# A change to a kernel

A Trainium2 kernel in raw Bass. Each change is traced through the code before it is run; then its result is given, and at the end why.

## The inputs

From the reference program:

~~~python
D_MODEL = 1024
BATCH = 1
SEQ = 128
DEPTH = 1
DEC_BATCH = 1
DEC_SEQ = 1024
PAST_LEN = 128
GRID_W = 64
GLA_HEADS = 4
GLA_KEY = D_MODEL // 2
GLA_VAL = D_MODEL
GLA_DK = GLA_KEY // GLA_HEADS
GLA_DV = GLA_VAL // GLA_HEADS
GATE_RANK = 16
GLA_TAU = 16.0
GLA_CHUNK = 64
S5_WIDTH = D_MODEL
S5_GROUP = 16
S5_GROUPS = S5_WIDTH // S5_GROUP
S5_STATE = 64
S5_CHUNK = 128
LRU_WIDTH = 3 * D_MODEL // 2
LRU_BLOCK = 128
LRU_BLOCKS = LRU_WIDTH // LRU_BLOCK
LRU_CONV = 4
LRU_C = 8.0
MLP_HIDDEN = 4 * D_MODEL
ALPHA = (2.0 * DEPTH) ** 0.25
BETA = (8.0 * DEPTH) ** -0.25
IN_WIDTHS = (GLA_KEY, GLA_KEY, GLA_VAL, GLA_VAL, 2 * GATE_RANK, S5_WIDTH, LRU_WIDTH, LRU_WIDTH, 3 * D_MODEL)
IN_COLS = sum(IN_WIDTHS)
kernel_name = "hybrid_gla_s5_rglru_flow_step"
F32 = jnp.float32
~~~

The reference program's inputs, by name, type and shape:

~~~text
x_prompt: float32 [1, 128, 1024]
x_sample: float32 [1, 1024, 1024]
state_gla: float32 [1, 1, 2, 4, 128, 256]
state_s5_re: float32 [1, 1, 2, 64, 64]
state_s5_im: float32 [1, 1, 2, 64, 64]
state_lru: float32 [1, 1, 2, 1536]
c: float32 [1, 1024]
c_ctx: float32 [1024]
w_ada: float32 [1, 1024, 6144]
b_ada: float32 [1, 6144]
w_in: float32 [1, 1024, 10272]
gla_w_gate: float32 [1, 2, 16, 512]
gla_b_gate: float32 [1, 2, 512]
gla_norm_g: float32 [1, 1024]
s5_lam_re: float32 [1, 2, 64, 64]
s5_lam_im: float32 [1, 2, 64, 64]
s5_log_step: float32 [1, 2, 64]
s5_b_re: float32 [1, 64, 64, 16]
s5_b_im: float32 [1, 64, 64, 16]
s5_c_re: float32 [1, 64, 16, 64]
s5_c_im: float32 [1, 64, 16, 64]
s5_d: float32 [1, 1024]
s5_w_glu: float32 [1, 1024, 1024]
lru_conv_w: float32 [1, 4, 1536]
lru_conv_b: float32 [1, 1536]
lru_w_a: float32 [1, 2, 12, 128, 128]
lru_b_a: float32 [1, 2, 1536]
lru_w_i: float32 [1, 2, 12, 128, 128]
lru_b_i: float32 [1, 2, 1536]
lru_lam: float32 [1, 2, 1536]
w_br_gla: float32 [1, 1024, 1024]
w_br_s5: float32 [1, 1024, 1024]
w_br_lru: float32 [1, 1536, 1024]
w_out: float32 [1, 1024, 1024]
ln1_g: float32 [1, 1024]
ln1_b: float32 [1, 1024]
ln2_g: float32 [1, 1024]
ln2_b: float32 [1, 1024]
w_mlp_in: float32 [1, 1024, 4096]
w_mlp_out: float32 [1, 4096, 1024]
~~~

## The kernel

This version passes the check below. Parts that the changes do not touch are left out, as marked.

~~~python
from contextlib import ExitStack
import numpy as np
import concourse.bass as bass
from concourse import mybir
F32 = mybir.dt.float32
F32R = mybir.dt.float32r
I32 = mybir.dt.int32
ALU = mybir.AluOpType
ACT = mybir.ActivationFunctionType
P = 128
D = 1024
KD = D // P
TC = 128
TS = 1024
T = TC + TS
NB = 3
BW = T // NB
# ... lines 18 to 21 left out
HEADS = 4
DK = 128
# ... lines 24 to 28 left out
LBLK = 12
CONV = 4
LRU_C = 8.0
NMOD1 = 2 * KD
# ... lines 33 to 35 left out
LXS = TC + 5
XCW = LXW - CONV + 1
XCS = LXS - LXC
GROUPS = 64
S5P = 64
S5I = 16
SCH = 8
NCH = T // SCH
# ... lines 44 to 46 left out
HG = 4
NHG = HID // P // HG
UW = 1024
# ... lines 50 to 60 left out
    def __init__(self, eng, sem, i=0, per=0):
        self.eng, self.sem, self.base, self.per, self.n = eng, sem, i * per, per, 0
    def mark(self, ins):
        ins.then_inc(self.sem, 1)
        self.n += 1
# ... lines 66 to 80 left out
class Early:
    COLS = 4 * T + HEADS * DK + 4 * HEADS + NPAIR + T // 2 + 2 * UW
    def __init__(self, nc, ctx):
        def sb(name, shape, dt=F32):
            return ctx.enter_context(nc.sbuf_tensor(name, shape, dt))
        self.glr, self.q = sb("glr", [P, T]), sb("q", [P, T])
        self.wgate = sb("wgate", [P, HEADS, DK])
        self.params = sb("gla_params", [P, HEADS, 4])
        self.qd, self.ki = sb("qd0", [P, T]), sb("ki0", [P, T])
# ... lines 90 to 95 stand in the diff
        self.zero = ctx.enter_context(nc.sbuf_tensor("zero", [P, 1], F32))[:, 0:1]
        self.psum = ctx.enter_context(nc.psum_tensor("bank", [P, 8 * 512], F32))
        self.bank = [self.psum[:, i * 512:(i + 1) * 512] for i in range(8)]
        self.stage, self.sems = 1, []
    def weight_buffers(self, ctx):
        self.raw, self.hi, self.lo = ([ctx.enter_context(self.nc.sbuf_tensor(f"w{self.stage}_{part}{s}", [P, UW], dt)) for s in range(2)]
                                      for part, dt in (("raw", F32), ("hi", F32R), ("lo", F32R)))
    def sem(self, name):
        self.sems.append(self.nc.alloc_semaphore(name=f"stage{self.stage}_{name}"))
        return self.sems[-1]
    def end_stage(self):
        self.nc.clear_and_free_semaphores(self.sems)
        self.nc.all_engine_barrier()
        self.stage, self.sems = self.stage + 1, []
def low_parts(pool, lo, raw, hi):
    for x in range(0, UW, UW // 4):
        part = slice(x, x + UW // 4)
        ins = pool.tensor_tensor(lo[:, part], raw[:, part], hi[:, part].bitcast(F32), ALU.subtract)
    return ins
class Stream:
    def __init__(self, core, name):
        self.core = core
        self.raw, self.hi, self.lo = [r[:] for r in core.raw], core.hi, core.lo
        self.raw_in = [core.sem(f"{name}_raw_in{s}") for s in range(2)]
        self.hi_done = core.sem(f"{name}_hi_done")
        self.split_done = core.sem(f"{name}_split_done")
        self.proj_done = core.sem(f"{name}_proj_done")
        self.bank_free = [core.sem(f"{name}_bank_free{s}") for s in range(2)]
# ... lines 124 to 128 left out
    def load(self, sync, u, par, src, width=UW):
        sync.wait_ge(self.split_done, u + 1)
        sync.dma_start(self.raw[par][:, 0:width], src).then_inc(self.raw_in[par], 16)
    def split(self, pool, u, par, q, groups_before, width=UW, used=None):
        pool.wait_ge(self.raw_in[par], 16 * q + 16)
        if used is None:
            pool.wait_ge(self.proj_done, groups_before + PROJ0)
        else:
            pool.wait_ge(used[0], used[1])
        w = slice(0, width)
        pool.tensor_tensor(self.hi[par][:, w], self.raw[par][:, w], self.core.zero.to_broadcast([P, width]),
                           ALU.add).then_inc(self.hi_done, 1)
        pool.wait_ge(self.hi_done, u + 1)
        pool.tensor_tensor(self.lo[par][:, w], self.raw[par][:, w], self.hi[par][:, w].bitcast(F32),
                           ALU.subtract).then_inc(self.split_done, 1)
# ... lines 144 to 151 left out
    def project(self, pe, u, par, q, rhi, rlo, set_=None, nk=KD, k0=0, wait_split=True, start=True, stop=True,
                free=None):
# ... lines 154 to 168 left out
def modulate_and_lru(core, hhi, hlo, mod, lctx, gctx):
    nc, dram = core.nc, core.dram
    with ExitStack() as ctx:
        ctx.callback(core.end_stage)
        def sb(name, shape, dt=F32):
            return ctx.enter_context(nc.sbuf_tensor(name, shape, dt))
        def sem(name):
            return core.sem(name)
        NSR, NSC = 4, 5
        S = Stream(core, "lru")
        with ExitStack() as early:
            def tmp_sb(name, shape):
                return early.enter_context(nc.sbuf_tensor(name, shape, F32))
# ... lines 182 to 184 left out
            crow = tmp_sb("crow", [P, 2, D])
# ... lines 186 to 190 left out
        s5_lam = lctx.enter_context(nc.sbuf_tensor("lam", [P, 3, GROUPS], F32))
# ... lines 192 to 198 left out
        it = [sb(f"it{d}", [P, T]) for d in range(2)]
# ... lines 200 to 210 left out
        bada = sb("bada", [P, NMOD1])
# ... lines 212 to 225 left out
        cvec_in, small_in, crow_in, silu_done, row_used, col_used, pos_done, h_done, hi_done, lo_done = (
            sem(n) for n in ("cvec_in", "small_in", "crow_in", "silu_done", "row_used", "col_used", "pos_done", "h_done", "hi_done",
                             "lo_done"))
# ... lines 229 to 254 left out
                def load_row(m):
                    if m >= NSR:
                        sync.wait_ge(row_used, 2 * (m - NSR + 1))
                    sync.dma_start(wrow[m % NSR][:], dram["w_ada_rows"][m]).then_inc(wrow_in[m % NSR], 16)
# ... lines 259 to 678 left out
def gla(core, hhi, hlo, pre, lam):
    nc, dram = core.nc, core.dram
    with ExitStack() as ctx:
        ctx.callback(core.end_stage)
        def sb(name, shape, dt=F32):
            return ctx.enter_context(nc.sbuf_tensor(name, shape, dt))
        def sem(name):
            return core.sem(name)
        S = Stream(core, "gla")
# ... lines 688 to 721 left out
        y_out = [sem(f"y_out{b}") for b in range(NB)]
# ... lines 723 to 726 left out
        LAST = HEADS - 1
# ... lines 728 to 733 left out
        SLOT = [0, 1, 0, 2, 1]
# ... lines 735 to 807 left out
        def last_use(u):
            kind, h, w = UNITS[u]
            if kind == "v":
                key = ("value", h, 0, NPAIR - 1)
                return AT_STEP[key], item_mm, ITEM[key] + 1
            n = FIRST_BAND[UNITS[u]] + NB - 1
            return AT_STEP[n] if n >= PRE_BANDS else BEFORE, band_mm, n + 1
        USED = {u: last_use(max(x for x in range(u) if SLOT[x] == SLOT[u])) for u in range(5, len(SLOT))}
        USED[4] = (BEFORE, band_mm, FIRST_BAND["q", 0, 0] + NB)
# ... lines 817 to 837 left out
        with nc.Block() as block:
# ... lines 839 to 850 left out
                def load(u):
                    src = dram["gla_units"][u] if u < len(UNITS) else dram["s5_units"][u - len(UNITS)]
                    S.load(sync, u, u % 2, src)
# ... lines 854 to 1124 left out
            def _(dve):
# ... lines 1126 to 1296 left out
                normalise(LAST, 2)
                resonate(LAST, 4)
                resonate(LAST, 5)
G4 = 4
# ... lines 1301 to 1307 stand in the diff
        def sb(name, shape, dt=F32):
            return ctx.enter_context(nc.sbuf_tensor(name, shape, dt))
        def sem(name):
            return core.sem(name)
        H1, H2 = slice(0, S5P), slice(S5P, P)
        UNITS_U, UNITS_G = KD, 3 * KD
        UNITS = UNITS_U + UNITS_G
        BANDS_U = NB * UNITS_U
        LEAD = 8
        HELD = 2
        LAST = NBT
        RESET = (NCC, NCS)
        S = Stream(core, "s5")
        S.raw, S.hi, S.lo = S.raw[::-1], S.hi[::-1], S.lo[::-1]
# ... lines 1322 to 1328 left out
        fins = sb("s5_fins", [P, 2, GROUPS])
# ... lines 1330 to 1333 left out
        with ExitStack() as early:
            def tmp_sb(name, shape):
                return early.enter_context(nc.sbuf_tensor(name, shape, F32))
# ... lines 1337 to 1373 left out
        yb = [sb(f"yb{s}", [P, G4, NCH]) for s in range(2)]
        kst = [sb(f"kst{s}", [32, G4, KW]) for s in range(2)]
# ... lines 1376 to 1394 stand in the diff
            return bank[:, :, 0:2 * NCH].rearrange("p b (g c) -> p b g c", c=NCH)
# ... lines 1396 to 1419 left out
        with nc.Block() as block:
            @block.sync
            def _(sync):
# ... lines 1423 to 1485 left out
                for n in range(LAST + 1):
                    for u in units_from(n):
                        load_unit(u)
                    if n + 1 < NBT:
# ... lines 1490 to 1492 left out
                        if n >= 1:
                            sync.wait_ge(rot_done, n)
                        load_tab(n + 1)
                    if n < NBT:
                        sync.wait_ge(item_free, K_ITEM[n] + 1)
                        kd = dram["kd"][n * G4:(n + 1) * G4].rearrange("g j d i -> j g (d i)")
                        ks = kst[n % 2]
                        sync.dma_start(kd[:, :, SCH * S5I:(2 * SCH - 1) * S5I],
# ... lines 1501 to 1507 stand in the diff
                            dst = dram["y_d"][m * G4 * S5I:(m + 1) * G4 * S5I].rearrange("(g i) t c -> i g t c", i=S5I)[:, :, t, :]
                            sync.dma_start(dst, yb[m % 2][t * S5I:(t + 1) * S5I]).then_inc(y_out[m % 2], 16)
                    if n < NBT:
                        sync.wait_ge(kd_out, 32 * n + 32)
                        if n >= 2:
                            sync.wait_ge(item_done, Y_ITEM[n - 2] + 1 + 1)
# ... lines 1514 to 1524 stand in the diff
                st = Chain(pool, pool_s)
                def input_weights(n):
                    gs = slice(n * G4, (n + 1) * G4)
# ... lines 1528 to 1554 left out
                for n in range(LAST + 1):
# ... lines 1556 to 1559 left out
                    if n + 2 < NBT:
# ... lines 1561 to 1566 stand in the diff
                    u, b = divmod(n, NB)
                    par = u % 2
                    if b == 0:
                        pe.wait_ge(S.split_done, u + 3)
# ... lines 1571 to 1573 left out
                    cols = slice(b * BW, (b + 1) * BW)
# ... lines 1575 to 1579 left out
                    mm.then_inc(band_done, 1)
# ... lines 1581 to 1665 left out
            def _(act):
# ... lines 1667 to 1776 left out
                for n in range(LAST + 1):
                    for b in bands(n, 0):
                        evac_gate(b)
                    if n + 1 < NBT:
                        evac_t(n + 1)
                    for b in bands(n, 1):
# ... lines 1783 to 1788 stand in the diff
                            b_blocks(n + 1)
                    for b in bands(n, 2):
                        evac_gate(b)
                    if n + 1 < NBT:
                        decay(n + 1)
                    if n:
# ... lines 1795 to 1800 stand in the diff
                TT, TS_, STT = dve.tensor_tensor, dve.tensor_scalar, dve.scalar_tensor_tensor
                M, A_, SB = ALU.mult, ALU.add, ALU.subtract
                re, im = lam[:, 0, :], lam[:, 1, :]
# ... lines 1804 to 1964 left out
                def states(n):
# ... lines 1966 to 1985 left out
                    dve.sem_inc(scan_done, 1)
# ... lines 1987 to 1997 left out
                    dve.sem_inc(rot_done, 1)
                for n in range(NBT):
                    if n == 1:
# ... lines 2001 to 2007 stand in the diff
        def sb(name, shape, dt=F32):
            return ctx.enter_context(nc.sbuf_tensor(name, shape, dt))
# ... lines 2010 to 2024 stand in the diff
        crow, wrow = scr[:, 0:2 * D], scr[:, 2 * D:3 * D]
        junk = core.psum[:, 6 * 512:8 * 512]
        NLATE = 6 * KD - NMOD1
        dot, bada = sb("mrg_dot", [P, NLATE, 2]), sb("mrg_bada", [P, NLATE])
        crow_in, crow_silu, row_in, row_used, bada_in = (
            sem(n) for n in ("crow_in", "crow_silu", "row_in", "row_used", "bada_in"))
# ... lines 2031 to 2035 left out
        gt = [sb(f"gt{s}", [P, T]) for s in range(2)]
        (used, filled, hi_f, glu_done, dve_s, merged_done) = (
            sem(n) for n in ("used", "filled", "hi_f", "glu_done", "dve_s", "merged_done"))
        yin_in = [sem(f"yin_in{s}") for s in range(4)]
        y_out = [sem(f"y_out{s}") for s in range(2)]
        gt_in = [sem(f"gt_in{s}") for s in range(2)]
# ... lines 2042 to 2053 left out
        (ln_in, const_done, vis_mm, act_free, dve_free, mixed, pos_added, xs_done, mean_mm, cent_done, sq_done, qs_done, var_mm,
         rs_done, xh_done, t_done, h_hi, lo_done, xa_done, ahi_done, alo_done, out_done, sum_s, y_stored) = (
            sem(n) for n in ("ln_in", "const_done", "vis_mm", "act_free", "dve_free", "mixed", "pos_added", "xs_done", "mean_mm",
                             "cent_done", "sq_done", "qs_done", "var_mm", "rs_done", "xh_done", "t_done", "h_hi", "lo_done",
# ... lines 2058 to 2063 stand in the diff
        U0 = UNIT[OUT]
        OUT_UNITS = [(4, 0), (5, 1), (0, 2), (1, 3), (2, 4), (3, 5), (6, 0), (7, 1), (4, 0), (5, 1), (6, 0), (7, 1)]
        M0 = U0 + len(OUT_UNITS)
        UG = 2 * HG
        END = M0 + UG * NHG
        SLOT = {U0 + n: slot for n, (_, slot) in enumerate(OUT_UNITS)}
# ... lines 2070 to 2075 left out
        for b, order in enumerate(OUT_ORDER):
# ... lines 2077 to 2102 left out
        for u in range(M0 - 4, END):
            before = [w for w in range(U0, u) if SLOT[w] == SLOT[u]]
# ... lines 2105 to 2110 left out
        def source(u):
            if u < M0:
                return dram["w_out"][OUT_UNITS[u - U0][0]]
            return dram["mlp_units"][u - M0]
        def band_cols(b):
            return slice(b * BW, (b + 1) * BW)
# ... lines 2117 to 2159 stand in the diff
                lo, hi = (x.rearrange("p (c t) -> p c t", t=SCH) for x in (lo, hi))
            dve.tensor_tensor(lo, src, hi, ALU.subtract).then_inc(filled, 1)
        with nc.Block() as block:
            @block.sync
# ... lines 2164 to 2172 stand in the diff
                def lru_units(m):
# ... lines 2174 to 2205 stand in the diff
                    sync.wait_ge(filled, FILL[OUT] + m + 1)
                    sync.dma_start(x1[:, m, :], dram["x_t"][m]).then_inc(x_in[m], 16)
                load(U0)
                load(U0 + 1)
# ... lines 2210 to 2229 left out
                def store_y(b, k0, k1):
                    sync.dma_start(dram["y"].rearrange("k p t -> p k t")[:, k0:k1, band_cols(b)],
                                   x1[:, k0:k1, band_cols(b)]).then_inc(y_stored, 16)
# ... lines 2233 to 2240 left out
                sync.wait_ge(last_done, 2)
                store_y(NB - 1, KD - 2, KD)
                sync.wait_ge(y_stored, 32 * NB + 16)
            @block.gpsimd
            def _(pool):
# ... lines 2246 to 2263 stand in the diff
                for u in range(U0, END):
                    pool.wait_ge(S.hi_done, u + 1)
                    pool.tensor_tensor(WLO[SLOT[u]], S.raw[u % 2], WHI[SLOT[u]].bitcast(F32),
                                       ALU.subtract).then_inc(S.split_done, 1)
                for n in range(TAIL, len(VISITS)):
# ... lines 2269 to 2273 left out
                    if m == 1:
                        ins = pool.tensor_tensor(xs, x1[:, 0, band_cols(b)], xk, ALU.add)
                    elif m:
                        pool.wait_ge(tail_sum, (KD - 2) * b + m - 1)
                        ins = pool.tensor_tensor(xs, xs, xk, ALU.add)
                    if m:
                        ins.then_inc(tail_sum, 1)
            @block.tensor
            def _(pe):
# ... lines 2283 to 2372 left out
                mean(2 * NB - 1, NB - 1)
# ... lines 2374 to 2399 stand in the diff
                    for b in range(NB):
# ... lines 2401 to 2419 stand in the diff
                        act.wait_ge(used, USED0 + USED[OUT] - (8 if u == U0 else 0))
                    else:
                        before = [w for w in range(U0, u) if SLOT[w] == SLOT[u]]
                        done = LAST_USE[before[-1]] if before else AT["in", NHG - 1, HG - 1, NB - 1]
                        act.wait_ge(vis_mm, done + 1)
                    act.activation(WHI[SLOT[u]], S.raw[u % 2], ACT.Copy).then_inc(S.hi_done, 1)
# ... lines 2426 to 2468 left out
                def high(b, ks):
                    for k in ks:
# ... lines 2471 to 2474 left out
                        ins.then_inc(t_done, 1)
                    for k in ks:
                        act.wait_ge(t_done, KD * b + k + 1)
                        act.activation(yhi[:, k, band_cols(b)], sq[:, k, :], ACT.Copy).then_inc(h_hi, 1)
# ... lines 2479 to 2486 left out
                for m in range(KD):
                    if m == KD - 1:
                        unit_hi(U0)
                        unit_hi(U0 + 1)
# ... lines 2491 to 2497 stand in the diff
                unit_hi(U0 + 3)
# ... lines 2499 to 2544 left out
                    final(NB - 1, k)
# ... lines 2546 to 2568 stand in the diff
                    dve.wait_ge(row_in, 16 * a + 16)
                    for c in range(2):
                        dve.scalar_tensor_tensor(junk, wrow, 1.0, crow[:, c * D:(c + 1) * D], ALU.mult, ALU.mult,
                                                 accum_out=dot[:, a, c:c + 1]).then_inc(row_used, 1)
                        dve.wait_ge(row_used, 2 * a + c + 1)
                def modulation():
                    dve.wait_ge(bada_in, 16)
                    st(dve.tensor_tensor(mod[:, NMOD1:6 * KD, :], dot[:], bada[:].unsqueeze(2).to_broadcast([P, NLATE, 2]), ALU.add))
                    st(dve.tensor_scalar(mod[:, 4 * KD:5 * KD, :], mod[:, 4 * KD:5 * KD, :], 1.0, None, ALU.add))
                def norm_vectors():
# ... lines 2579 to 2583 left out
                    st(dve.tensor_tensor(bmod, bmod, mod[:, 3 * KD:4 * KD, :], ALU.add))
                    dve.sem_inc(ln_made, 1)
                def gated(ph, m):
# ... lines 2587 to 2593 stand in the diff
                        if ph == LRU:
                            ins = dve.tensor_tensor(dst, bk, g, ALU.mult)
                            ins.then_inc(S.bank_free[par], 1)
                        else:
                            st(dve.tensor_tensor(g, bk, g, ALU.mult))
                            dve.tensor_tensor(dst, dst, g, ALU.add).then_inc(S.bank_free[par], 1)
                    dve.wait_ge(S.bank_free[par], 3 * (4 * ph + m // 2) + 6)
# ... lines 2601 to 2631 stand in the diff
                def add_grid(n):
# ... lines 2633 to 2762 left out
                for k in range(KD - 2, KD):
                    dve.wait_ge(xh_done, KD * (2 * NB - 1) + k + 1)
                    xk = x1[:, k, band_cols(NB - 1)]
                    dve.tensor_scalar(xk, xk, lnp[:, 2, k:k + 1], lnp[:, 3, k:k + 1], ALU.mult, ALU.add).then_inc(last_done, 1)
def build(nc, dram):
# ... lines 2768 to 2773 stand in the diff
            core.weight_buffers(hctx)
            with ExitStack() as lctx:
# ... lines 2776 to 2785 stand in the diff
def tables():
    quarter = D // 4
# ... lines 2788 to 2796 left out
def layout(a):
    f = {n: np.asarray(v) for n, v in a.items()}
    cols = np.cumsum((0, 512, 512, 1024, 1024, 32, 1024, 1536, 1536, 3072))
    w_in = f["w_in"][0]
    part = [w_in[:, cols[n]:cols[n + 1]] for n in range(9)]
    q, k, v, r, glr, u, lx, ly, gates = part
# ... lines 2803 to 2845 left out
    for i in range(S5I):
        skip[:, i, :, i] = f["s5_d"][0].reshape(GROUPS * S5I // P, P // S5I, S5I)[:, :, i].T
# ... lines 2848 to 2857 stand in the diff
        return np.ascontiguousarray(vec.reshape(KD, P).T)
# ... lines 2859 to 2874 left out
    arrays, dram = {}, {}
    for name, a in layout(inputs).items():
        arrays[f"in_{name}"] = a
        dram[name] = nc.dram_tensor(f"in_{name}", a.shape, mybir.dt.from_np(a.dtype), kind="ExternalInput").ap()
    for name, shape in SCRATCH.items():
        dram[name] = nc.dram_tensor(f"mid_{name}", shape, F32, kind="Internal").ap()
    for name, shape in OUTPUTS.items():
        dram[name] = nc.dram_tensor(f"out_{name}", shape, F32, kind="ExternalOutput").ap()
# ... lines 2883 to 2889 left out
~~~

## The check

Each version is built for the chip and then run in the instruction-level simulator with its race detector on. The run must end, and the outputs must be finite and agree with the reference within bounds. A version can fail by a data race, a semaphore race, a deadlock, NaN or inf, wrong values, a read of memory that it has not written, or a refusal by the build. The simulator fills memory that was never written with NaN and refuses most reads of bytes that still belong to an earlier tile. The race detector takes semaphore waits and drains, with what follows from them, as order. Queue order serves between TensorE's matmuls and transposes, except in the row-tile case below; on another engine it does not order a compute instruction's write after an earlier compute instruction's read, whatever the distance. It also counts as data races, when nothing orders them, two engines on one PSUM bank and 32-partition quadrant, reads included; two matmuls from different row tiles of one tiling mode into one bank and quadrant; and two Pool instructions in which different Q7 cores both read or both write the same 16 partitions, the cores being counted from each operand's start partition. A wait on an engine's compute instruction covers its earlier compute instructions. Most reads of SBUF or PSUM bytes last written under another tensor's name are refused, padding included.

## Change 1, to the kernel above

~~~diff
--- before.py
+++ after.py
@@ -90,6 +90,26 @@
         self.mids = sb("mids0", [P, NPAIR])
         self.run = sb("run", [P, T], mybir.dt.bfloat16)
         self.hi, self.lo = sb("gla_hi", [P, UW], F32R), sb("gla_lo", [P, UW], F32R)
+class Merge:
+    LEAD = 2
+    def __init__(self, nc, ctx):
+        def sb(name, shape, dt=F32):
+            return ctx.enter_context(nc.sbuf_tensor(name, shape, dt))
+        self.nc = nc
+        self.x1 = sb("x1", [P, KD, T])
+        self.raw, self.hi, self.lo = ([sb(f"mw_{part}{s}", [P, UW], dt) for s in range(2)]
+                                      for part, dt in (("raw", F32), ("hi", F32R), ("lo", F32R)))
+        self.y = sb("mrg_y", [P, LBLK, 2, T], F32R)
+        self.cols = KD * T + 6 * UW + 2 * LBLK * T
+        self.yb = None
+    def alloc_sems(self):
+        def sem(name):
+            return self.nc.alloc_semaphore(name=f"lead_{name}")
+        self.y_out = [sem(f"y_out{s}") for s in range(2)]
+        self.y_in = [sem(f"y_in{k}") for k in range(KD)]
+        self.w_in = [sem(f"w_in{s}") for s in range(2)]
+        self.w_hi, self.w_lo, self.y_hi, self.y_lo = (sem(n) for n in ("w_hi", "w_lo", "y_hi", "y_lo"))
+        return self.y_out + self.y_in + self.w_in + [self.w_hi, self.w_lo, self.y_hi, self.y_lo]
 class Core:
     def __init__(self, nc, ctx, dram):
         self.nc, self.ctx, self.dram = nc, ctx, dram
@@ -1301,7 +1321,7 @@
 NBT = GROUPS // G4
 LAGS = SCH + 1
 KW = SCH * S5I
-def s5_and_gates(core, hhi, hlo, lam):
+def s5_and_gates(core, hhi, hlo, lam, merge):
     nc, dram = core.nc, core.dram
     with ExitStack() as ctx:
         ctx.callback(core.end_stage)
@@ -1376,19 +1396,22 @@
         v = sb("s5v", [P, 2, G4, NCH])
         (p_in, act_p, trig, dve_s, pw_done, pq_done, bb_done, lag_mm, lag_done, lag_out, tab_done, tab_in0, tab_in1,
          band_done, band_free, item_done, item_free, w_done, w_free, wt_done, ca_done, pool_s, coef_done, bblk_done,
-         scan_done, rot_done, fin_s, hn_done, kd_out, y_out0, y_out1, fin_out, const_done) = (
+         scan_done, rot_done, fin_s, hn_done, kd_out, fin_out, const_done) = (
             sem(n) for n in (
                 "p_in", "act_p", "trig", "dve_s", "pw_done", "pq_done", "bb_done", "lag_mm", "lag_done", "lag_out",
                 "tab_done", "tab_in0", "tab_in1", "band_done", "band_free", "item_done", "item_free", "w_done", "w_free",
                 "wt_done", "ca_done", "pool_s", "coef_done", "bblk_done", "scan_done", "rot_done", "fin_s", "hn_done",
-                "kd_out", "y_out0", "y_out1", "fin_out", "const_done"))
+                "kd_out", "fin_out", "const_done"))
         blk_clear = sem("blk_clear")
         tab_out = [sem(f"tab_out{s}") for s in range(2)]
         ub_in = [sem(f"ub_in{s}") for s in range(3)]
         wia_in = [sem(f"wia_in{s}") for s in range(2)]
         u_st = [sem(f"u_st{s}") for s in range(2)]
         gate_out = [sem(f"s5_gate_out{s}") for s in range(2)]
-        tab_in, y_out = [tab_in0, tab_in1], [y_out0, y_out1]
+        tab_in = [tab_in0, tab_in1]
+        merge_sems = merge.alloc_sems()
+        y_out, merge.yb = merge.y_out, yb[(NBT - 1) % 2]
+        GATED = 3 + BANDS_U + NB * UNITS_G
         bank_r = core.psum[:, 4 * 512:6 * 512].rearrange("p (b x) -> p b x", b=2)
         bank_i = core.psum[:, 6 * 512:8 * 512].rearrange("p (b x) -> p b x", b=2)
         def w_view(bank):
@@ -1501,7 +1524,17 @@
                                        ks[0:S5I, :, 0:(SCH - 1) * S5I]).then_inc(kd_out, 16)
                         sync.dma_start(kd[:, :, 0:(SCH - 1) * S5I],
                                        ks[S5I:2 * S5I, :, S5I:SCH * S5I]).then_inc(kd_out, 16)
-                    if n:
+                    if n == LAST:
+                        sync.wait_ge(band_done, GATED)
+                        def lead_tile(k):
+                            sync.dma_start(merge.x1[:, k, :], dram["y_lru"][k + 1]).then_inc(merge.y_in[k], 16)
+                        sync.dma_start(merge.raw[0][:], dram["w_br_lru"][0][:, 0:UW]).then_inc(merge.w_in[0], 16)
+                        for k in range(3):
+                            lead_tile(k)
+                        sync.dma_start(merge.raw[1][:, 0:4 * P], dram["w_br_lru"][0][:, UW:UW + 4 * P]).then_inc(merge.w_in[1], 16)
+                        for k in range(3, KD):
+                            lead_tile(k)
+                    elif n:
                         sync.wait_ge(item_free, Y_ITEM[n - 1] + 1 + 1)
                         m = n - 1
                         for t in range(SCH):
@@ -1514,11 +1547,8 @@
                         for s in range(SCH):
                             d0 = (SCH - 1 - s) * S5I
                             sync.dma_start(wias[n % 2][s * S5I:(s + 1) * S5I], kd[:, :, d0:d0 + P]).then_inc(wia_in[n % 2], 16)
-                sync.wait_ge(fin_s, 2 * NBT)
-                sync.dma_start(dram["new_s5"], fins[:]).then_inc(fin_out, 16)
                 sync.wait_ge(fin_out, 16)
                 for s in range(2):
-                    sync.wait_ge(y_out[s], 128 * (NBT // 2))
                     sync.wait_ge(gate_out[s], 16 * (UNITS_G // 2))
             @block.gpsimd
             def _(pool):
@@ -1561,6 +1591,11 @@
                         input_weights(n + 2)
                     splits(bands(n, 2))
                     splits(bands(n, 3))
+                pool.wait_ge(merge.w_hi, 1)
+                low_parts(pool, merge.lo[0], merge.raw[0], merge.hi[0]).then_inc(merge.w_lo, 1)
+                pool.wait_ge(merge.w_hi, 2)
+                pool.tensor_tensor(merge.lo[1][:, 0:4 * P], merge.raw[1][:, 0:4 * P], merge.hi[1][:, 0:4 * P].bitcast(F32),
+                                   ALU.subtract).then_inc(merge.w_lo, 1)
             @block.tensor
             def _(pe):
                 def band(n):
@@ -1783,6 +1818,13 @@
                         evac_gate(b)
                     if n:
                         resets(n - 1)
+                    if n == LAST:
+                        act.wait_ge(fin_s, 2 * NBT)
+                        act.dma_start(dram["new_s5"], fins[:]).then_inc(fin_out, 16)
+                        act.wait_ge(merge.w_in[0], 16)
+                        act.activation(merge.hi[0][:], merge.raw[0][:], ACT.Copy).then_inc(merge.w_hi, 1)
+                        act.wait_ge(merge.y_in[0], 16)
+                        act.activation(merge.y[:, 0, 0, :], merge.x1[:, 0, :], ACT.Copy).then_inc(merge.y_hi, 1)
                     if n < NBT:
                         evac_k(n)
                         if n + 1 < NBT:
@@ -1795,6 +1837,11 @@
                         evac_y(n - 1)
                     for b in bands(n, 3):
                         evac_gate(b)
+                for k in range(1, Merge.LEAD):
+                    act.wait_ge(merge.y_in[k], 16)
+                    act.activation(merge.y[:, k, 0, :], merge.x1[:, k, :], ACT.Copy).then_inc(merge.y_hi, 1)
+                act.wait_ge(merge.w_in[1], 16)
+                act.activation(merge.hi[1][:, 0:4 * P], merge.raw[1][:, 0:4 * P], ACT.Copy).then_inc(merge.w_hi, 1)
             @block.vector
             def _(dve):
                 st = Chain(dve, dve_s)
@@ -2001,7 +2048,12 @@
                         dve.wait_ge(const_done, 1)
                     output_weights(n)
                     states(n)
-def merge_and_mlp(core, mod, x1):
+                for k in range(Merge.LEAD):
+                    dve.wait_ge(merge.y_hi, k + 1)
+                    dve.tensor_tensor(merge.y[:, k, 1, :], merge.x1[:, k, :], merge.y[:, k, 0, :].bitcast(F32),
+                                      ALU.subtract).then_inc(merge.y_lo, 1)
+        core.sems += merge_sems
+def merge_and_mlp(core, mod, merge):
     nc, dram = core.nc, core.dram
     with ExitStack() as ctx:
         ctx.callback(core.end_stage)
@@ -2010,15 +2062,15 @@
         def sem(name):
             return core.sem(name)
         USED0 = 9
-        GLU, LRU, GLA_, S5_, OUT = range(5)
-        ORDER = [list(range(8)), [8, 9, 10, 11, 0, 1, 2, 3, 4, 5, 6, 7], [8, 9, 10, 11, 0, 1, 2, 3],
-                 [4, 5, 6, 7, 8, 9, 10, 11], list(range(8))]
-        USED = [0, 64, 160, 224, 288]
-        FILL = [0, 8, 20, 28, 36]
-        UNIT = [0, 8, 24, 32, 40]
+        LRU, GLU, GLA_, S5_, OUT = range(5)
+        ORDER = [list(range(12)), list(range(8)), [8, 9, 10, 11, 0, 1, 2, 3], [4, 5, 6, 7, 8, 9, 10, 11], list(range(8))]
+        USED = [0, 96, 160, 224, 288]
+        FILL = [0, 12, 20, 28, 36]
+        UNIT = [0, 16, 24, 32, 40]
+        x1 = merge.x1
+        core.raw, core.hi, core.lo = merge.raw, merge.hi, merge.lo
         S = Stream(core, "mrg")
-        yhi = sb("yhi", [P, LBLK, T], F32R)
-        ylo = sb("ylo", [P, LBLK, T], F32R)
+        yhi, ylo = merge.y[:, :, 0, :], merge.y[:, :, 1, :]
         yin_mem = sb("yin", [P, 4 * T])
         yin = [yin_mem[:, s * T:(s + 1) * T] for s in range(4)]
         scr = sb("mrg_scr", [P, 3 * D])
@@ -2058,6 +2110,8 @@
                              "xa_done", "ahi_done", "alo_done", "out_done", "sum_s", "y_stored"))
         sd_s, ln_made, tail_sum, last_done = sem("sd_s"), sem("ln_made"), sem("tail_sum"), sem("last_done")
         x_in = [sem(f"x_in{m}") for m in range(KD)]
+        GATED = {LRU: 0, GLA_: 1, S5_: 2}
+        WEIGHTS = {GLU: "w_glu", GLA_: "w_br_gla", S5_: "w_br_s5"}
         WHI = [S.hi[0][:], S.hi[1][:]] + [yhi[:, n, 0:UW] for n in (8, 9, 10, 11, 0, 1)]
         WLO = [S.lo[0][:], S.lo[1][:]] + [ylo[:, n, 0:UW] for n in (8, 9, 10, 11, 0, 1)]
         OUT_ORDER = [[4, 5, 0, 1, 2, 3, 6, 7], [6, 7, 0, 1, 2, 3, 4, 5], [4, 5, 0, 1, 6, 7, 2, 3]]
@@ -2117,43 +2171,48 @@
         def parts(b):
             return [(0, 0, TC), (1, TC, BW)] if b == 0 else [(1, b * BW, (b + 1) * BW)]
         loads = []
-        for ph, name, off in ((LRU, "y_lru", 1), (GLA_, "y_gla", 2), (S5_, "y_s5", 0)):
+        for ph, name, off in ((LRU, "y_lru", 1), (GLU, "y_d", 0), (GLA_, "y_gla", 2), (S5_, "y_s5", 0)):
             for k, slot in enumerate(ORDER[ph]):
-                tile = slot if ph == LRU else k
-                loads.append((name, tile + off, slot))
+                loads.append((name, k + off, slot))
         def last_use(ph, slot):
             k = len(ORDER[ph])
             return USED0 + USED[ph] + 7 * k + ORDER[ph].index(slot) + 1
-        free_at = ([None] * 4 + [last_use(GLU, s) for s in range(8)] + [last_use(LRU, s) for s in (8, 9, 10, 11, 0, 1, 2, 3)]
-                   + [last_use(LRU, s) for s in (4, 5, 6, 7)] + [last_use(GLA_, s) for s in (8, 9, 10, 11)])
+        free_at = ([None] * 12 + [last_use(LRU, s) for s in range(8)] + [last_use(LRU, s) for s in (8, 9, 10, 11)]
+                   + [last_use(GLU, s) for s in range(8)] + [last_use(GLA_, s) for s in (8, 9, 10, 11)])
+        def ring(f):
+            return f % 4, 16 * (f // 4 - 1)
         def turned(tile):
             return tile[:].rearrange("p (t c) -> p c t", t=SCH)
-        def issue(act, n):
-            if n < len(loads):
-                name, tile, _ = loads[n]
-                act.dma_start(yin[n % 4][:], dram[name][tile]).then_inc(yin_in[n % 4], 16)
-        def fill_act(act, n, src=None, slot=None, f=None):
+        def issue(act, f):
+            if f < len(loads):
+                name, tile, _ = loads[f]
+                src = dram[name][tile] if name != "y_d" else dram[name][tile * P:(tile + 1) * P].rearrange("p t c -> p (t c)")
+                if name == "y_s5":
+                    act.wait_ge(y_out[tile % 2], 16 * (tile // 2 + 1))
+                act.dma_start(yin[f % 4][:], src).then_inc(yin_in[f % 4], 16)
+        def raw_tile(f):
+            if f < KD:
+                return x1[:, f, :]
+            return turned(yin[f % 4]) if loads[f][0] == "y_d" else yin[f % 4][:]
+        def fill_act(act, f, src=None, slot=None):
             if src is None:
-                _, _, slot = loads[n]
-                f = n + 8
-                if 1 <= n < 4:
-                    act.wait_ge(filled, f)
-                    issue(act, n + 3)
-                elif n >= 6:
+                src, slot = raw_tile(f), loads[f][2]
+                if f >= 14:
                     act.wait_ge(filled, f - 1)
-                    issue(act, n + 2)
-                act.wait_ge(yin_in[n % 4], 16 * (KD // 4 + n // 4 + 1))
-                if free_at[n] is not None:
-                    act.wait_ge(used, free_at[n])
-                src = yin[n % 4][:]
+                    issue(act, f + 2)
+                if f < KD:
+                    act.wait_ge(merge.y_in[f], 16)
+                else:
+                    act.wait_ge(yin_in[f % 4], ring(f)[1])
+                if free_at[f] is not None:
+                    act.wait_ge(used, free_at[f])
             dst = yhi[:, slot, :]
             if len(src.shape) == 3:
                 dst = dst.rearrange("p (c t) -> p c t", t=SCH)
             act.activation(dst, src, ACT.Copy).then_inc(hi_f, 1)
-        def fill_dve(dve, n, src=None, slot=None, f=None):
+        def fill_dve(dve, f, src=None, slot=None):
             if src is None:
-                _, _, slot = loads[n]
-                f, src = n + 8, yin[n % 4][:]
+                src, slot = raw_tile(f), loads[f][2]
             dve.wait_ge(hi_f, f + 1)
             lo, hi = ylo[:, slot, :], yhi[:, slot, :].bitcast(F32)
             if len(src.shape) == 3:
@@ -2164,9 +2223,12 @@
             def _(sync):
                 S.prime(sync)
                 sync.sem_inc(used, USED0)
-                with sync.Fori(0, 4) as i:
-                    for j in range(2):
-                        S.load(sync, 2 * i + j, j, dram["w_glu"][bass.ds(2 * i + j, 1)].rearrange("a p n -> (a p) n"))
+                sync.sem_inc(S.split_done, 2)
+                sync.sem_inc(S.hi_done, 2)
+                sync.sem_inc(S.raw_in[0], 16)
+                sync.sem_inc(S.raw_in[1], 16)
+                sync.sem_inc(hi_f, Merge.LEAD)
+                sync.sem_inc(filled, Merge.LEAD)
                 def tile_of(src, idx, q, par):
                     sync.wait_ge(S.bank_free[par], 3 * q + 3)
                     sync.dma_start(gt[par][:], dram[src][bass.ds(idx, 1)].rearrange("a p n -> (a p) n")).then_inc(gt_in[par], 16)
@@ -2174,32 +2236,59 @@
                     w = dram["w_br_lru"][bass.ds(m, 1)].rearrange("a p n -> (a p) n")
                     S.load(sync, UNIT[LRU] + 2 * m, 0, w[:, 0:UW])
                     S.load(sync, UNIT[LRU] + 2 * m + 1, 1, w[:, UW:UW + 4 * P], 4 * P)
+                def tile_unit(ph, m, par):
+                    S.load(sync, UNIT[ph] + m, par, dram[WEIGHTS[ph]][bass.ds(m, 1)].rearrange("a p n -> (a p) n"))
                 def load_row(a, used_rows):
                     if used_rows is not None:
                         sync.wait_ge(row_used, used_rows)
                     sync.dma_start(wrow, dram["w_ada_rows"][bass.ds(NROW + a, 1)].rearrange("a p n -> (a p) n")).then_inc(row_in, 16)
-                lru_units(0)
+                for f in range(KD, LBLK):
+                    sync.dma_start(yin[f % 4][:], dram["y_lru"][f + 1]).then_inc(yin_in[f % 4], 16)
                 lru_units(1)
+                tile_of("gates", 2 * KD, 0, 0)
+                tile_of("gates", 2 * KD + 1, 0, 1)
+                last = NBT - 1
+                for t in range(SCH):
+                    dst = dram["y_d"][last * G4 * S5I:(last + 1) * G4 * S5I].rearrange("(g i) t c -> i g t c", i=S5I)[:, :, t, :]
+                    sync.dma_start(dst, merge.yb[t * S5I:(t + 1) * S5I]).then_inc(merge.y_out[last % 2], 16)
+                sync.dma_start(crow, dram["crow"].rearrange("c d -> (c d)").partition_broadcast(P)).then_inc(crow_in, 16)
+                sync.dma_start(bada[:], dram["bada"][:, NMOD1:6 * KD]).then_inc(bada_in, 16)
+                for m in range(2, 4):
+                    lru_units(m)
+                    tile_of("gates", 2 * KD + m, m // 2, m % 2)
+                load_row(0, None)
+                lru_units(4)
+                tile_of("gates", 2 * KD + 4, 2, 0)
+                for m in range(5, KD):
+                    lru_units(m)
+                    tile_of("gates", 2 * KD + m, m // 2, m % 2)
+                    for a in (2 * m - 9, 2 * m - 8):
+                        load_row(a, 2 * a)
+                for m in range(2):
+                    tile_unit(GLU, m, m)
+                load_row(7, 14)
+                for m in range(2, KD):
+                    tile_unit(GLU, m, m % 2)
+                    load_row(6 + m, 12 + 2 * m)
+                for m in range(2):
+                    tile_unit(GLA_, m, m)
+                    load_row(14 + m, 28 + 2 * m)
                 for s in range(2):
                     sync.wait_ge(y_out[s], 16 * (KD // 2))
-                tile_of("gates", 2 * KD, 4, 0)
-                load_row(0, None)
-                tile_of("gates", 2 * KD + 1, 4, 1)
-                load_row(1, 2)
-                load_row(2, 4)
+                for m in range(2):
+                    tile_of("gates", m, 4 * GLA_, m)
+                load_row(16, 32)
+                load_row(17, 34)
                 with sync.Fori(1, 4) as i:
                     for j in range(2):
-                        lru_units(2 * i + j)
-                        tile_of("gates", 2 * KD + 2 * i + j, 4 + i, j)
-                        for x in range(2):
-                            load_row(4 * i + 2 * j + x - 1, 8 * i + 4 * j + 2 * x - 2)
-                load_row(2 * KD - 1, 4 * KD - 2)
-                for ph, w, src, t0, a0 in ((GLA_, "w_br_gla", "gates", 0, 2 * KD), (S5_, "w_br_s5", "gates", KD, 3 * KD)):
-                    with sync.Fori(0, 4) as i:
-                        for j in range(2):
-                            S.load(sync, UNIT[ph] + 2 * i + j, j, dram[w][bass.ds(2 * i + j, 1)].rearrange("a p n -> (a p) n"))
-                            tile_of(src, t0 + 2 * i + j, 4 * ph + i, j)
-                            load_row(a0 + 2 * i + j, 2 * a0 + 4 * i + 2 * j)
+                        tile_unit(GLA_, 2 * i + j, j)
+                        tile_of("gates", 2 * i + j, 4 * GLA_ + i, j)
+                        load_row(2 * KD + 2 * i + j, 4 * KD + 4 * i + 2 * j)
+                with sync.Fori(0, 4) as i:
+                    for j in range(2):
+                        tile_unit(S5_, 2 * i + j, j)
+                        tile_of("gates", KD + 2 * i + j, 4 * S5_ + i, j)
+                        load_row(3 * KD + 2 * i + j, 6 * KD + 4 * i + 2 * j)
                 def load(u):
                     S.load(sync, u, u % 2, source(u))
                 def load_x(m):
@@ -2246,18 +2335,13 @@
                 pool.memset(eps[:], LN_EPS).then_inc(const_done, 1)
                 def split(u, par, q, used_at, width=UW):
                     S.split(pool, u, par, q, None, width, (used, used_at + USED0))
-                with pool.Fori(0, 4) as i:
-                    for j in range(2):
-                        split(2 * i + j, j, i, 16 * i + 8 * j - 8)
-                with pool.Fori(0, 4) as i:
-                    for j in range(2):
-                        before = USED[LRU] + 24 * i + 12 * j
-                        split(UNIT[LRU] + 4 * i + 2 * j, 0, 4 + 2 * i + j, before - 4)
-                        split(UNIT[LRU] + 4 * i + 2 * j + 1, 1, 4 + 2 * i + j, before, 4 * P)
-                for ph in (GLA_, S5_):
+                for m in range(1, KD):
+                    split(UNIT[LRU] + 2 * m, 0, m, 12 * m - 4)
+                    split(UNIT[LRU] + 2 * m + 1, 1, m, 12 * m, 4 * P)
+                for ph in (GLU, GLA_, S5_):
                     with pool.Fori(0, 4) as i:
                         for j in range(2):
-                            extra = 4 if ph == GLA_ and j == 0 else 0
+                            extra = 4 if ph == GLU and j == 0 else 0
                             split(UNIT[ph] + 2 * i + j, j, UNIT[ph] // 2 + i, USED[ph] + 16 * i + 8 * j - 8 + extra)
                 pool.wait_ge(row_used, 2 * NLATE)
                 pool.memset(ones, 1.0 / D).then_inc(const_done, 1)
@@ -2374,26 +2458,20 @@
                 variance(2 * NB - 1)
             @block.scalar
             def _(act):
-                def issue_s5(k):
-                    act.dma_start(yin[k % 4][:], dram["y_d"][k * P:(k + 1) * P].rearrange("p t c -> p (t c)")).then_inc(yin_in[k % 4], 16)
-                for k in range(4):
-                    issue_s5(k)
-                act.dma_start(crow, dram["crow"].rearrange("c d -> (c d)").partition_broadcast(P)).then_inc(crow_in, 16)
-                act.dma_start(bada[:], dram["bada"][:, NMOD1:6 * KD]).then_inc(bada_in, 16)
-                for k in range(KD):
-                    if k >= 2 and k + 2 < KD:
-                        act.wait_ge(filled, k - 1)
-                        issue_s5(k + 2)
-                    act.wait_ge(yin_in[k % 4], 16 * (k // 4 + 1))
-                    fill_act(act, None, turned(yin[k % 4]), k, k)
+                for f in range(Merge.LEAD, LBLK):
+                    fill_act(act, f)
+                for s in range(2):
+                    act.wait_ge(merge.y_out[s], 128 * (NBT // 2))
+                for f in range(12, 16):
+                    act.wait_ge(filled, f - 3)
+                    issue(act, f)
                 act.wait_ge(crow_in, 16)
                 act.activation(crow, crow, ACT.Silu).then_inc(crow_silu, 1)
-                for n in range(4):
-                    act.wait_ge(filled, n + 5)
-                    issue(act, n)
+                for f in range(12, 20):
+                    fill_act(act, f)
                 for m in range(KD):
                     if m < 2:
-                        act.wait_ge(filled, KD)
+                        act.wait_ge(S.bank_free[m], 3 + 12 * GLU)
                     else:
                         act.wait_ge(y_out[m % 2], 16 * (m // 2))
                     act.wait_ge(used, USED0 + USED[GLU] + 8 * (m + 1))
@@ -2401,19 +2479,14 @@
                         act.activation(gt[m % 2][:, b * BW:(b + 1) * BW], core.bank[3 * (m % 2) + b][:, 0:BW],
                                        ACT.Sigmoid).then_inc(S.bank_free[m % 2], 1)
                     if m < 4:
-                        fill_act(act, m)
-                    if m == 4:
-                        act.wait_ge(filled, KD + 4)
-                        issue(act, 7)
+                        fill_act(act, 20 + m)
                     if m == KD - 1:
-                        for n in range(4, 9):
-                            fill_act(act, n)
+                        for f in range(24, 28):
+                            fill_act(act, f)
                     act.wait_ge(glu_done, m + 1)
                     act.dma_start(dram["y_s5"][m], gt[m % 2][:]).then_inc(y_out[m % 2], 16)
-                for n in range(9, 12):
-                    fill_act(act, n)
-                for n in range(12, 28):
-                    fill_act(act, n)
+                for f in range(28, 36):
+                    fill_act(act, f)
                 def unit_hi(u):
                     act.wait_ge(S.raw_in[u % 2], 16 * (u // 2) + 16)
                     if u < U0 + 6:
@@ -2491,7 +2564,7 @@
                     act.wait_ge(merged_done, m + 1)
                     if m >= 4:
                         act.wait_ge(used, last_use(S5_, m))
-                    fill_act(act, None, x1[:, m, :], m, FILL[OUT] + m)
+                    fill_act(act, FILL[OUT] + m, x1[:, m, :], m)
                 act.wait_ge(const_done, 2)
                 act.wait_ge(filled, FILL[OUT])
                 unit_hi(U0 + 2)
@@ -2546,23 +2619,8 @@
             @block.vector
             def _(dve):
                 st = Chain(dve, dve_s)
-                for k in range(KD):
-                    dve.wait_ge(yin_in[k % 4], 16 * (k // 4 + 1))
-                    fill_dve(dve, None, turned(yin[k % 4]), k, k)
-                for m in range(KD):
-                    if m == KD - 1:
-                        for n in range(4, 8):
-                            fill_dve(dve, n)
-                    dve.wait_ge(S.bank_free[m % 2], 3 * (m // 2) + 6)
-                    gm = gt[m % 2][:]
-                    tmp = x1[:, m % 2, :]
-                    st(dve.tensor_tensor(tmp, yhi[:, m, :].bitcast(F32), ylo[:, m, :].bitcast(F32), ALU.add))
-                    dve.tensor_tensor(gm, gm, tmp, ALU.mult).then_inc(glu_done, 1)
-                    dve.wait_ge(glu_done, m + 1)
-                    if m < 4:
-                        fill_dve(dve, m)
-                for n in range(8, 12):
-                    fill_dve(dve, n)
+                for f in range(Merge.LEAD, LBLK):
+                    fill_dve(dve, f)
                 def dots(a):
                     if a == 0:
                         dve.wait_ge(crow_silu, 1)
@@ -2587,7 +2645,7 @@
                     k = len(ORDER[ph])
                     par = m % 2
                     dve.wait_ge(used, USED0 + USED[ph] + k * (m + 1))
-                    dve.wait_ge(gt_in[par], 16 * (4 * (ph - 1) + m // 2 + 1))
+                    dve.wait_ge(gt_in[par], 16 * (4 * GATED[ph] + m // 2 + 1))
                     for b in range(NB):
                         cols = slice(b * BW, (b + 1) * BW)
                         bk, dst, g = core.bank[3 * par + b][:, 0:BW], x1[:, m, cols], gt[par][:, cols]
@@ -2601,31 +2659,48 @@
                     if ph == S5_:
                         dve.sem_inc(merged_done, 1)
                 for m in range(KD):
-                    dots(2 * m)
-                    dots(2 * m + 1)
+                    if m >= 4:
+                        dots(2 * m - 8)
+                        dots(2 * m - 7)
                     if m == KD - 1:
-                        for n in range(12, 20):
-                            fill_dve(dve, n)
+                        for f in range(12, 20):
+                            fill_dve(dve, f)
                     gated(LRU, m)
+                for m in range(KD):
+                    dots(KD + m)
+                    if m == KD - 1:
+                        for f in range(24, 28):
+                            fill_dve(dve, f)
+                    dve.wait_ge(S.bank_free[m % 2], 12 * GLU + 3 * (m // 2) + 6)
+                    for b in range(NB):
+                        gm, tmp = gt[m % 2][:, band_cols(b)], core.bank[6 + b % 2][:, 0:BW]
+                        st(dve.tensor_tensor(tmp, yhi[:, m, band_cols(b)].bitcast(F32), ylo[:, m, band_cols(b)].bitcast(F32), ALU.add))
+                        ins = dve.tensor_tensor(gm, gm, tmp, ALU.mult)
+                        if b < NB - 1:
+                            st.mark(ins)
+                    ins.then_inc(glu_done, 1)
+                    dve.wait_ge(glu_done, m + 1)
+                    if m < 4:
+                        fill_dve(dve, 20 + m)
+                for f in range(28, 32):
+                    fill_dve(dve, f)
                 for m in range(KD):
                     dots(2 * KD + m)
                     if m == KD - 1:
-                        for n in range(24, 28):
-                            fill_dve(dve, n)
+                        for f in range(32, 36):
+                            fill_dve(dve, f)
                     gated(GLA_, m)
-                    if m < 4:
-                        fill_dve(dve, 20 + m)
                 for m in range(KD):
                     dots(3 * KD + m)
                     if m == KD - 1:
                         modulation()
                     gated(S5_, m)
                     if m < 4:
-                        fill_dve(dve, None, x1[:, m, :], m, FILL[OUT] + m)
+                        fill_dve(dve, FILL[OUT] + m, x1[:, m, :], m)
                     if m == KD - 2:
                         for n in range(4, KD - 1):
-                            fill_dve(dve, None, x1[:, n, :], n, FILL[OUT] + n)
-                fill_dve(dve, None, x1[:, KD - 1, :], KD - 1, FILL[OUT] + KD - 1)
+                            fill_dve(dve, FILL[OUT] + n, x1[:, n, :], n)
+                fill_dve(dve, FILL[OUT] + KD - 1, x1[:, KD - 1, :], KD - 1)
                 norm_vectors()
                 dve.wait_ge(pos_in, 32)
                 su = Chain(dve, sum_s)
@@ -2768,6 +2843,8 @@
     with ExitStack() as ctx:
         core = Core(nc, ctx, dram)
         mod = ctx.enter_context(nc.sbuf_tensor("mod", [P, 6 * KD, 2], F32))
+        with ExitStack() as over:
+            merge = Merge(nc, over)
         with ExitStack() as hctx:
             hhi = hctx.enter_context(nc.sbuf_tensor("hhi", [P, KD, T], F32R))
             hlo = hctx.enter_context(nc.sbuf_tensor("hlo", [P, KD, T], F32R))
@@ -2776,10 +2853,9 @@
                 with ExitStack() as gctx:
                     pre, lam = modulate_and_lru(core, hhi, hlo, mod, lctx, gctx)
                     gla(core, hhi, hlo, pre, lam)
-                s5_and_gates(core, hhi, hlo, lam)
-        x1 = ctx.enter_context(nc.sbuf_tensor("x1", [P, KD, T], F32))
-        core.weight_buffers(ctx)
-        merge_and_mlp(core, mod, x1)
+                s5_and_gates(core, hhi, hlo, lam, merge)
+        ctx.enter_context(nc.sbuf_tensor("merge_hold", [P, merge.cols], F32))
+        merge_and_mlp(core, mod, merge)
 def units(w, tiles):
     k, m = w.shape
     return np.ascontiguousarray(w.reshape(k // P, P, m // P, P).transpose(2, 1, 0, 3)).reshape(m // P, P, k)[tiles]
@@ -2848,10 +2924,7 @@
     out["s5_skip"] = skip.reshape(P, GROUPS * S5I // P, S5I)
     st = np.stack([f["state_s5_re"][0, 0], f["state_s5_im"][0, 0]])
     out["s5_init"] = np.ascontiguousarray(st.transpose(1, 3, 0, 2)).reshape(P, 2, GROUPS)
-    order = [LBLK - HG + k for k in range(HG)] + list(range(LBLK - HG))
-    w = f["w_br_lru"][0].reshape(LBLK, P, D)[order].reshape(LBLK * P, D)
-    out["w_br_lru"] = units(w, slice(None))
-    for name in ("w_br_gla", "w_br_s5", "w_out"):
+    for name in ("w_br_lru", "w_br_gla", "w_br_s5", "w_out"):
         out[name] = units(f[name][0], slice(None))
     out["w_glu"] = units(f["s5_w_glu"][0], slice(None))
     def columns(vec):
~~~

### Trace

1. Hunks in order.
- `class Merge`: declares x1, mw_raw/hi/lo and mrg_y, plus `alloc_sems`, which makes 15 semaphores: y_out 2, y_in 8, w_in 2 and w_hi, w_lo, y_hi, y_lo (16 with all four counted).
- `s5_and_gates`: takes `merge`. Its y_out becomes `merge.y_out`, and `merge.yb` is yb[1].
- Sync in s5: at n == LAST, it loads weights and eight LRU tiles in place of the last y_d store. The waits on y_out and the new_s5 store leave this queue.
- Pool, ACT and DVE in s5: they do the low and high parts of unit 0, unit 1 and tiles 0 and 1. `core.sems += merge_sems` follows the block.
- `merge_and_mlp`: phases are reordered to LRU, GLU, GLA, S5, OUT. Fill numbers, unit numbers, gate counts and row loads are rewritten. The last y_d store moves here.
- `build`: Merge is laid out in `over`, released, then covered by merge_hold. `layout` drops the row permutation of w_br_lru.

2. Layout in fp32 columns from Merge's base: x1 is 8*1152 = 9216, the six weight buffers take 6144 (9216 to 15360), and y is 12*2*1152 = 27648, ending at 43008. `merge.cols` gives 9216 + 6144 + 27648 = 43008, so merge_hold has the right size. The old x1, weight buffers, yhi and ylo had the same sum, so growth is nil.

3. What do the early writes cover? hhi lies at 0 to 9216, hlo at 9216 to 18432, and stage 1's w_raw0 and w_raw1 at 18432 to 20480. y[:,0] is 15360 to 17664 and y[:,1] is 17664 to 19968, reaching into w_raw0 and w_raw1. The loads come after `sync.wait_ge(band_done, GATED)`, with GATED = 3 + 24 + 72 = 99. Every projection is then meant to be complete, and with it the splits it waited for. ACT's writes follow w_in and y_in, and so follow that wait. The initial 3 in band_done is in lines left out, but 96 bands plus 3 fits the constant's form.

4. Could that wait jam ACT? At LAST, ACT waits for `merge.w_in[0]` before evacuating bands(n, 3). If group 3 at LAST held more bands than free banks, PE would stop. The body of `bands` is left out, so this stays open and carries little weight.

5. The early split for unit 0: ACT increments w_hi to 1, then Pool does `low_parts`. Tile 0: y_hi 1, then DVE subtracts. Tile 1: ACT waits `merge.y_in[1]`, then y_hi 2. Unit 1: w_hi 2 after w_in[1]. These operands are SBUF, legal for Pool and DVE. Nobody in s5 waits on y_in[2] to y_in[7]: `range(1, Merge.LEAD)` is only k = 1. Those six DMAs may still be in flight when the block ends, and ACT in the next stage is to wait for them: `act.wait_ge(merge.y_in[f], 16)` for f = 2..7.

6. Do those semaphores survive the stage change? `ctx.callback(core.end_stage)` runs when the `with ExitStack() as ctx` body of s5_and_gates is left. `core.sems += merge_sems` has eight columns of indentation, the level of that body, so it runs before the callback. `end_stage` then executes `self.nc.clear_and_free_semaphores(self.sems)` on a list that holds all of merge_sems, and only later sets `self.sems = []`. The merge semaphores are therefore cleared and freed at the end of s5, not kept.

7. Consequences on the clear. DMAs for x1[:,2..7] increment y_in[2..7], and no wait orders these increments before the clear. Sync's end waits are only `fin_out` and `gate_out`; the old `sync.wait_ge(y_out[s], 128 * (NBT // 2))` is gone. An engine drain or barrier does not wait for the completion of these SP DMAs; the Trainium skill's DMA page gives the completion semaphore as the only order a kernel has. If the clear comes first, an increment lands afterwards; if it comes last, the count is lost.

8. Consequences after the clear. ACT waits `merge.y_out[s]` for 128*8 = 1024. Before the clear, y_out[0] is to receive eight groups of 128 and y_out[1] seven; the last group of y_out[1] comes from the merge stage. After a clear, y_out[1] can gain only 128 of its own and y_out[0] none. Further, the freed numbers may be handed out by `core.sem` for the merge stage, so that other increments could meet the waits on y_in and y_out. Without aliasing, ACT stops for good already at y_in[2] if that DMA had landed before the clear.

9. Remaining places. Seeds: sync sets split_done and hi_done +2, raw_in +16 each, and hi_f and filled +2, matching two units and two tiles. Fills 8..11 use yin ring targets 16*(8//4-1) = 16; fills 12..15 use 32; fill 35 uses 16*7 = 112. DVE LRU fills run 2..11, then 12..19, 20..23, 24..27, 28..31, 32..35, each once. Gate counts: LRU 0, GLA 1, S5 2 give gt_in targets up to 16*12 = 192, matching 24 tiles over two slots. Rows: m = 5 loads 1 and 2, m = 7 loads 5 and 6, then 7, 8..13, 14, 15, 16, 17 and on to 31; none is missing.

10. The GLU temporary sits in `core.bank[6 + b % 2]`, also the region of `junk`; both are written by DVE, and `st` chains the first write. The product reads only one PSUM tensor, so it is legal.

11. `merge.yb` is read in the next stage while ACT fills slots 2 to 11. Its place depends on s5 allocations that are left out, so overlap cannot be settled.

12. Weighing: the certain fault is the clear of semaphores that are still in use. It is met first as the clear at s5's end, unordered with DMA increments on y_in[2..7], and then by waits that reused numbers can satisfy. The hang on y_in or y_out comes later, and is the second candidate. The forecast is a semaphore race, with a deadlock next.

Verdict before the run: it fails with a semaphore race (chance of passing: 5 in 100).

### Result

The version failed with a semaphore race.

~~~text
SemaphoreRace: Pool (I-15999) clears semaphore 155:lead_y_in3 from 16 to 0 but is not ordered after these increments of it, which may then land after it:
  SP (I-10363) (incremented it to 16)
~~~

## Trying a fix

Steps 6 and 7 found it: `core.sems += merge_sems` precedes the callback, so Pool I-15999 clears lead_y_in3 unordered with SP I-10363's increment to 16. Adoption must follow `end_stage`. The seeds of hi_f and filled also lack order, against ACT's and DVE's early increments, so they move there.

~~~diff
--- before.py
+++ after.py
@@ -2053,5 +2053,5 @@
                     dve.tensor_tensor(merge.y[:, k, 1, :], merge.x1[:, k, :], merge.y[:, k, 0, :].bitcast(F32),
                                       ALU.subtract).then_inc(merge.y_lo, 1)
-        core.sems += merge_sems
+    core.sems += merge_sems
 def merge_and_mlp(core, mod, merge):
     nc, dram = core.nc, core.dram
@@ -2228,6 +2228,4 @@
                 sync.sem_inc(S.raw_in[0], 16)
                 sync.sem_inc(S.raw_in[1], 16)
-                sync.sem_inc(hi_f, Merge.LEAD)
-                sync.sem_inc(filled, Merge.LEAD)
                 def tile_of(src, idx, q, par):
                     sync.wait_ge(S.bank_free[par], 3 * q + 3)
@@ -2459,4 +2457,5 @@
             @block.scalar
             def _(act):
+                act.sem_inc(hi_f, Merge.LEAD)
                 for f in range(Merge.LEAD, LBLK):
                     fill_act(act, f)
@@ -2620,4 +2619,5 @@
             def _(dve):
                 st = Chain(dve, dve_s)
+                dve.sem_inc(filled, Merge.LEAD)
                 for f in range(Merge.LEAD, LBLK):
                     fill_dve(dve, f)
~~~

Outside the `with`, the 15 semaphores join the fresh list and are cleared only after the merge stage, whose ACT waits for y_in[2..7] and both y_out. Each moved seed now precedes its own engine's increments; the totals stay. The stage holds 15 more semaphores, likely within 256, the count on the core, of which some are reserved. The main risk is hidden: DMAs out of yb now outlive s5, and left-out placements may let merge tensors overwrite it. Chance of passing: 66 in 100.

The patched version passed the check.

The run confirms that the dedented line cures the semaphore race: the clear now follows the merge stage's waits (not run on a chip). Nothing of the change is given up. The moved seeds were not tested alone, so their need is unproven. "15 more semaphores" is false: 2 + 8 + 2 + 4 = 16. "likely within 256" and the worry about `yb` guess at left-out lines; the check found no fault in either.

## Why change 1 failed

By the message, a clear must be ordered after every earlier increment of its semaphore. The Trainium skill's DMA page adds that a DMA is ordered for a kernel by its completion semaphore alone. Before the change, s5's SP waited for `y_out[s]` to reach `128 * (NBT // 2)` ahead of the clear, and the tiles' loads had their waits in their own stage.

A chip would be harmed (not run). An increment may land after the clear. The clear also destroys `y_out[0]`'s count, though ACT later waits for 1024, so that wait hangs unless a reused number feeds it.

The trace in hindsight. The forecast was right; steps 5 to 7 decided it. Step 1's "makes 15 semaphores" is false: its own bracket gives 16. Steps 5 and 7 likely take in one tile too many. The load with `merge.w_in[1]` follows tile 2's on the same SP queue, ACT waits for it in s5, and a DMA engine's semaphore increment lands after its earlier writes. The fault stands for y_in[3..7], and the message names y_in3.

Step 9 checked the amounts of the seeds and missed their order. Sync seeds `hi_f` with 2, while ACT's fills 2 to 7 wait only for `merge.y_in`, which nothing in that stage orders after the seed. DVE's first wait, for 3, could be met by 2 + 1 or by three of ACT's own: likely a second semaphore race, though no run showed it. The patched version seeds `hi_f` on ACT and `filled` on DVE.

Step 8's hang is not run. Steps 3, 4 and 11 lean on left-out lines; the patched version's pass settles their doubts only for the checker.

To carry over. When a change carries semaphores across a stage boundary, check which stage's clear list holds them and whether every increment, a DMA's above all, is ordered before that clear. For counts seeded by one engine and continued by another, check the order of the increments as well as their sum.
